# A change to a kernel

A Trainium2 kernel in raw Bass. Each change is traced through the code before it is run; then its result is given, and at the end why.

## The inputs

From the reference program:

~~~python
D_MODEL = 1024
BATCH = 1
SEQ = 256
DEPTH = 2
DEC_BATCH = 8
DEC_SEQ = 16
PAST_LEN = 128
CHUNK = 64
N_META = 16
MIX_WIDTH = D_MODEL
ATTN_WIDTH = MIX_WIDTH // 2
POOL_WIDTH = MIX_WIDTH - ATTN_WIDTH
HEAD_DIM = 64
N_HEADS = ATTN_WIDTH // (2 * HEAD_DIM)
POOL_WINDOWS = (2, 4, 8, 16)
N_POOL_GROUPS = len(POOL_WINDOWS)
POOL_GROUP_WIDTH = POOL_WIDTH // N_POOL_GROUPS
POOL_STATE = max(POOL_WINDOWS) - 1
IN_COLS = 3 * ATTN_WIDTH + POOL_WIDTH
N_EXPERTS = 16
N_EXPERT_GROUPS = 4
EXPERTS_PER_GROUP = N_EXPERTS // N_EXPERT_GROUPS
TOP_K = 2
D_EXPERT = D_MODEL // 2
Q_BLOCK = 128
ALPHA = (2 * DEPTH) ** 0.25
BETA = (8 * DEPTH) ** -0.25
LN_EPS = 1e-5
kernel_name = 'hybrid_stream_diffattn_pool_grouped_moe'
_drawn_inputs = setup_inputs
def setup_inputs(seed: int = 0) -> dict:
    key = jax.random.key(seed)
    ks = jax.random.split(key, 24)
    f32 = jnp.float32
    def nrm(k, shape, scale):
        return jax.random.normal(k, shape, f32) * scale
    v_col_scale = jnp.ones((IN_COLS,), f32).at[2 * ATTN_WIDTH:3 * ATTN_WIDTH].set(BETA)
    return {
        'x_prompt': nrm(ks[0], (BATCH, SEQ, D_MODEL), 1.0),
        'x_sample': nrm(ks[1], (DEC_BATCH, DEC_SEQ, D_MODEL), 1.0),
        'cache_k': nrm(ks[2], (DEPTH, DEC_BATCH, PAST_LEN, N_HEADS, 2 * HEAD_DIM), 1.0),
        'cache_v': nrm(ks[3], (DEPTH, DEC_BATCH, PAST_LEN, N_HEADS, 2 * HEAD_DIM), BETA),
        'state_pool': nrm(ks[4], (DEPTH, DEC_BATCH, POOL_STATE, POOL_WIDTH), 1.0),
        'meta_tokens': nrm(ks[5], (N_META, D_MODEL), 1.0),
        'ln_in_g': 1.0 + nrm(ks[6], (D_MODEL,), 0.05),
        'ln_in_b': nrm(ks[7], (D_MODEL,), 0.02),
        'w_in': nrm(ks[8], (DEPTH, D_MODEL, IN_COLS), D_MODEL ** -0.5) * v_col_scale,
        'lambda_qk': nrm(ks[9], (DEPTH, 4, HEAD_DIM), 0.1),
        'subln_w': 1.0 + nrm(ks[10], (DEPTH, 2 * HEAD_DIM), 0.05),
        'w_pool': nrm(ks[11], (DEPTH, N_POOL_GROUPS, POOL_GROUP_WIDTH, POOL_GROUP_WIDTH), POOL_GROUP_WIDTH ** -0.5),
        'pool_scale': 1.0 + nrm(ks[12], (DEPTH, POOL_WIDTH), 0.1),
        'w_out': nrm(ks[13], (DEPTH, MIX_WIDTH, D_MODEL), MIX_WIDTH ** -0.5 * BETA),
        'ln1_g': 1.0 + nrm(ks[14], (DEPTH, D_MODEL), 0.05),
        'ln1_b': nrm(ks[15], (DEPTH, D_MODEL), 0.02),
        'router_w': nrm(ks[16], (D_MODEL, N_EXPERTS), D_MODEL ** -0.5),
        'router_b': nrm(ks[17], (N_EXPERTS,), 0.01),
        'w_gate': nrm(ks[18], (DEPTH, N_EXPERTS, D_MODEL, D_EXPERT), D_MODEL ** -0.5),
        'w_up': nrm(ks[19], (DEPTH, N_EXPERTS, D_MODEL, D_EXPERT), D_MODEL ** -0.5),
        'w_down': nrm(ks[20], (DEPTH, N_EXPERTS, D_EXPERT, D_MODEL), D_EXPERT ** -0.5 * BETA),
        'ln2_g': 1.0 + nrm(ks[21], (DEPTH, D_MODEL), 0.05),
        'ln2_b': nrm(ks[22], (DEPTH, D_MODEL), 0.02),
    }
def setup_inputs(seed=0):
    import zlib
    import numpy as np
    out = dict(_drawn_inputs(seed))
    spreads = {}
    factors = {}
    for name, (base, spread) in spreads.items():
        noise = np.random.default_rng([zlib.crc32(name.encode()), seed]).standard_normal(out[name].shape)
        drawn = base * np.exp(spread * noise) if base else spread * noise
        out[name] = __import__('jax').numpy.asarray(drawn.astype(out[name].dtype))
    for name, factor in factors.items():
        out[name] = (out[name] * factor).astype(out[name].dtype)
    return out
~~~

## The kernel

This version passes the check below. Parts that the changes do not touch are left out, as marked.

~~~python
from contextlib import ExitStack
import numpy as np
import concourse.bass as bass
from concourse import mybir
F32 = mybir.dt.float32
F32R = mybir.dt.float32r
I32 = mybir.dt.int32
U32 = mybir.dt.uint32
ALU = mybir.AluOpType
ACT = mybir.ActivationFunctionType
X = mybir.AxisListType.X
DEPTH, D, NMETA, SEQ, DB, DS, PAST = 2, 1024, 16, 256, 8, 16, 128
P = 128
KT = D // P
HEADS, HD = 4, 64
AW = HEADS * 2 * HD
NTOK = NMETA + SEQ + DB * DS
TC = [16, 144, 272, 0]
TN = [128, 128, 128, 16]
# ... lines 20 to 22 left out
ALPHA = float((2 * DEPTH) ** 0.25)
# ... lines 24 to 36 left out
C_ID, C_LN, C_HALF, C_EARLY = 0, 128, 128 + 16 * NORMS, 130 + 16 * NORMS
# ... lines 38 to 41 left out
C_SUB, C_SCALE, C_RW, C_RB, C_END = (C_POOL + n for n in (64, 66, 74, 202, 218))
# ... lines 43 to 63 left out
    for col, first, n in ((C_D1, 128, 272), (C_D0, 0, 144)):
# ... lines 65 to 84 left out
def tiles_of(l):
    return range(4) if l + 1 < DEPTH else range(3)
# ... lines 87 to 90 left out
Q_, K_, V_, U_ = range(4)
# ... lines 92 to 124 left out
def program(nc, t, o):
    ctx = ExitStack()
    with ctx:
# ... lines 128 to 132 left out
        def rounded(name, base, first, n):
            return nc.alloc_sbuf_tensor_at(name, [P, n], F32R, offset=start[base] + 4 * first)
        def sem(name):
            return ctx.enter_context(nc.semaphore(name))
        PS = ctx.enter_context(nc.psum_tensor("PS", [P, 8, 512], F32))
        ring = sb("ring", [P, SLOTS, CH])
        H = sb("H", [P, 4, D])
        FT = sb("FT", [P, KT, NTOK])
        QK = sb("QK", [P, 2 * HEADS * NTOK])
        CT = sb("CT", [P, C_END - 0])
        M = sb("M", [P, 7216])
        N = sb("N", [P, 5608])
# ... lines 145 to 147 left out
        cols = sb("cols", [P, DEPTH])
        lam = sb("lam", [P, 8])
        stats = sb("stats", [P, 4, 16])
        gates = sb("gates", [P, 4, 2])
# ... lines 152 to 162 left out
        V = M[:, 4416:6464].rearrange("p (t n) -> p t n", t=4)
# ... lines 164 to 189 left out
        rcp, best, first, pick, psum, total = (N[:, 150 + 2 * i:152 + 2 * i] for i in range(6))
        many = N[:, 162:166]
        where8 = sb("where8", [P, 8], U32)
        rw = CT[:, C_RW:C_RW + KT * NE].rearrange("p (k e) -> p k e", k=KT)
# ... lines 194 to 202 left out
        yb = [a.rearrange("p (k n) -> p k n", k=2) for a in (M[:, 0:2048], M[:, 2048:4096], QK[:, 0:2048],
                                                             N[:, 2816:4864])]
        gb = M[:, 4160:6208].rearrange("p (k n) -> p k n", k=2)
        lq = N[:, 2048:2560].rearrange("p (l n) -> p l n", l=DEPTH)
# ... lines 207 to 210 left out
        us = nc.dram_tensor("us", (DEPTH, DB, DS, AW), F32, kind="Internal").ap()
        landed = [sem(f"slot_landed{s}") for s in range(SLOTS)]
        x_in = [sem(f"x_in{j}") for j in range(4)]
        early_in, consts_in, lq_in, gb_in = sem("early_in"), sem("consts_in"), sem("lq_in"), sem("gb_in")
        ck_in, cv_in = sem("ck_in"), sem("cv_in")
        state_in, wpool_in = sem("state_in"), sem("wpool_in")
        lam_sum, lam_exp, lam_done, qz_zero = sem("lam_sum"), sem("lam_exp"), sem("lam_done"), sem("qz_zero")
        dve_step, pool_step, act_step = sem("dve_step"), sem("pool_step"), sem("act_step")
        ln_var, ln_rstd, z_done, h_done = sem("ln_var"), sem("ln_rstd"), sem("z_done"), sem("h_done")
        hx_ps, hx_dve, hx_act = sem("hx_ps"), sem("hx_dve"), sem("hx_act")
        proj_ps, proj_sb, qz_done = sem("proj_ps"), sem("proj_sb"), sem("qz_done")
        task_ps, task_act, task_dve = sem("task_ps"), sem("task_act"), sem("task_dve")
        score_ps, score_max, exp_done, w_done = sem("score_ps"), sem("score_max"), sem("exp_done"), sem("w_done")
        av_ps, sq_done, rs_done, o_scaled, mix_done = (
            sem("av_ps"), sem("sq_done"), sem("rs_done"), sem("o_scaled"), sem("mix_done"))
        cv_used = sem("cv_used")
        d4_done = sem("d4_done")
        k_out, v_out, u_out, us_out = sem("k_out"), sem("v_out"), sem("u_out"), sem("us_out")
        op_ps, res_done = sem("op_ps"), sem("res_done")
        xs_out = sem("xs_out")
        lg_ps, lg_max, ex_done, mask_done, rank_ps, rank_read = (
            sem("lg_ps"), sem("lg_max"), sem("ex_done"), sem("mask_done"), sem("rank_ps"), sem("rank_read"))
        hot_done, total_ps, idx_in, idx_ps, idx_ready, routed = (
            sem("hot_done"), sem("total_ps"), sem("idx_in"), sem("idx_ps"), sem("idx_ready"), sem("routed"))
        xg_in = [sem(f"xg_in{i}") for i in range(2)]
        xg_zero = sem("xg_zero")
        xt_ps, xt_hi, xt_lo = sem("xt_ps"), sem("xt_hi"), sem("xt_lo")
        up_hi, up_lo, up_used = sem("up_hi"), sem("up_lo"), sem("up_used")
        down_hi, down_lo, down_used = sem("down_hi"), sem("down_lo"), sem("down_used")
        silu_done, hid_done = sem("silu_done"), sem("hid_done")
# ... lines 241 to 247 stand in the diff
        rank_moved = sem("rank_moved")
        pool_past_wait = sem("pool_past_wait")
        block = ctx.enter_context(nc.Block())
        def dense_use(l, rb):
            return l + PAIRS * rb
        def round_use(l, rb, r):
# ... lines 254 to 256 left out
            return ring[:, s, j * SUB:(j + 1) * SUB], w_lo[:, c:c + SUB]
        def z_of(q):
            return Z1 if q in LN1 else Z2
        def order(q):
            return tuple(tiles_of((q - 1) // 2)) if q else (0, 1, 2, 3)
        def ln_count(q, n):
# ... lines 263 to 268 stand in the diff
                n = view.shape[-1]
                sp.dma_start(ring[:, s, :].rearrange("p (k n) -> p k n", n=n), view).then_inc(landed[s], 16)
            def expert(w, l, e):
                return w[l, bass.ds(e, 1), :, :].rearrange("o (k p) n -> p (o k) n", p=P)
            def load_up(l, e, s, E, dense):
                for n, (w, was) in enumerate((("w_gate", dense[0]), ("w_up", dense[1]))):
                    if was is None:
                        sp.wait_ge(up_used, 8 * E - 12 + 4 * n)
                    else:
                        sp.wait_ge(*was)
                    load(s + n, expert(t[w], l, e))
            def load_down(l, e, s, E, was):
                if was is None:
                    sp.wait_ge(down_used, 4 * E - 4)
                else:
                    sp.wait_ge(*was)
                load(s, expert(t["w_down"], l, e))
            def round_(l, E0, first_round):
                d = [(proj_ps, 16 * l + 1 + max(POS[4 * h + c] for c in range(4))) for h in range(HEADS)]
                d += [(op_ps, 4 * l + len(tiles_of(l))), (op_ps, 4 * l + len(tiles_of(l)))]
# ... lines 289 to 297 left out
                with sp.Fori(2, PAIRS) as i:
# ... lines 299 to 305 left out
            sp.dma_start(H[:, 0, :], t["x_prompt"][0, 0:P, :]).then_inc(x_in[0], 16)
            sp.dma_start(H[:, 1, :], t["x_prompt"][0, P:2 * P, :]).then_inc(x_in[1], 16)
            sp.dma_start(H[:, 2, :], t["x_sample"].rearrange("b t n -> (b t) n")).then_inc(x_in[2], 16)
            sp.dma_start(H[0:NMETA, 3, :], t["meta_tokens"]).then_inc(x_in[3], 16)
            for l in range(DEPTH):
# ... lines 311 to 313 left out
                for s in (0, 1, 3, 4, 5, 2) if l > 0 else range(SLOTS):
                    w, c = ("w_in", s) if s < 4 else ("w_out", s - 4)
                    if l > 0 and s == 3:
                        for j in range(4):
                            sp.wait_ge(y_in[j], 16 * l)
                    if l > 0:
                        sp.wait_ge(*last[s])
                    load(s, t[w][l, :, c * 512:(c + 1) * 512].rearrange("(k p) n -> p k n", p=P))
                    if l == 0 and s == 0:
                        for k, row in ((0, t["ln_in_g"]), (1, t["ln_in_b"])):
                            sp.dma_start(gb[:, k, :], row.partition_broadcast(P)).then_inc(gb_in, 16)
                        sp.dma_start(lq.rearrange("p l n -> p (l n)"),
                                     t["lambda_qk"].rearrange("l i d -> (l i d)").partition_broadcast(P)
                                     ).then_inc(lq_in, 16)
                        sp.dma_start(CT[:, C_EARLY:C_END], t["table"][:, C_EARLY:C_END]).then_inc(consts_in, 16)
                round_(l, 16 * rb, True)
                sp.wait_ge(routed, l + 1)
                more = sp.value_load(more_rounds[0:1, 0:1], min_val=0, max_val=3)
                R = more + 1
                with sp.If(more > 0):
# ... lines 334 to 339 stand in the diff
                pe.wait_ge(landed[s], 16 * (use + 1))
            def turn_z(q, n):
                j = order(q)[n]
                pe.wait_ge(z_done, ln_count(q, n))
                if 4 * q + n >= 2:
# ... lines 345 to 358 stand in the diff
                j, q = order(LN1[l])[n], LN1[l]
                pe.wait_ge(hx_dve, 4 * q + n + 1)
                pe.wait_ge(hx_act, 4 * q + n + 1)
                if n >= 2:
                    pe.wait_ge(rank_read, 4 * l + n - 1)
                if n >= 1:
                    pe.wait_ge(ex_done, 4 * l + n)
                for k in range(KT):
                    mm = pe.matmul(PS[0:TN[j], 4, 0:NE], FT[:, k, TC[j]:TC[j] + TN[j]], rw[:, k, :], start=(k == 0),
                                   stop=(k == KT - 1))
                mm.then_inc(lg_ps, 1)
            def rank(l, n):
                tiles = order(LN1[l])
                j = tiles[n]
                pe.wait_ge(ex_done, 4 * l + n + 1)
                pe.wait_ge(mask_done, 4 * l + n)
                for m in range(n):
                    i = tiles[m]
                    pe.matmul(PS[0:TN[j], 4, 64:64 + NE], ones[0:TN[i], 0:TN[j]], mask[0:TN[i], i, :], start=(m == 0),
                              stop=False)
                pe.wait_ge(mask_done, 4 * l + n + 1)
                pe.matmul(PS[0:TN[j], 4, 64:64 + NE], tri[0:TN[j], 0:TN[j]], mask[0:TN[j], j, :], start=(n == 0),
                          stop=True).then_inc(rank_ps, 1)
            def totals(l):
                tiles = order(LN1[l])
                pe.wait_ge(res_done, 4 * l + len(tiles))
                for n, j in enumerate(tiles):
                    mm = pe.matmul(PS[:, 6 * (len(tiles) % 2), 0:NE], ones[0:TN[j], :], mask[0:TN[j], j, :],
                                   start=(n == 0), stop=(n == len(tiles) - 1))
                mm.then_inc(total_ps, 1)
            def index_part(l, n, bank):
                tiles = order(LN1[l])
                j = tiles[n]
                for k in range(2):
                    mm = pe.matmul(PS[:, bank, 0:2 * NE], hot[k][0:TN[j], j, :], vals[0:TN[j], j, k, :],
                                   start=(n == 0 and k == 0), stop=(n == len(tiles) - 1 and k == 1))
# ... lines 395 to 400 left out
            def proj(l, m, use):
# ... lines 402 to 405 left out
                w = ring[:, h, :].rearrange("p (k n) -> p k n", k=KT)
                for k in range(KT):
                    mm = pe.matmul(PS[:, n % 2, 0:NTOK], w[:, k, c * P:(c + 1) * P], FT[:, k, :],
                                   start=(k == 0), stop=(k == KT - 1))
# ... lines 410 to 425 left out
            def rows_turned(l, kind, h):
# ... lines 427 to 429 left out
                for y, x in enumerate((1, 2) if kind == "u" else range(4)):
                    mm = pe.transpose(PS[0:TN[x], bank, y * P:(y + 1) * P], src[:, TC[x]:TC[x] + TN[x]], ident)
# ... lines 432 to 438 left out
            def scores(l, i):
# ... lines 440 to 446 left out
                for m in range(2):
                    r = slice(64 * m, 64 * m + 64)
                    if kind in ("frames1", "frames0"):
                        q0, n = (TC[1], 272) if kind == "frames1" else (TC[0], 144)
# ... lines 451 to 478 left out
            def av(l, i):
# ... lines 480 to 493 left out
                else:
# ... lines 495 to 501 left out
                    pe.sem_inc(cv_used, 1)
# ... lines 503 to 576 left out
            def out_proj(l, use):
                tiles = order(LN1[l])
# ... lines 579 to 610 left out
            def moe_round(l, rb, r):
# ... lines 612 to 642 left out
                def turn_hid(i, par, first):
                    E = 16 * (rb + r) + 2 * i + par
                    pe.wait_ge(hid_done, E + 1)
                    if not first:
# ... lines 647 to 650 left out
                def down(i, par, first):
# ... lines 652 to 654 left out
                    if not first:
                        pe.wait_ge(o_sb, E)
                    for j in range(4):
# ... lines 658 to 660 left out
                        for h in (h_hi, h_lo):
                            for half in range(2):
                                pe.matmul(PS[:, 5 + half, :], h[:, c], w_hi[j][:, half * 512:(half + 1) * 512],
                                          start=(j == 0 and h is h_hi), stop=False)
                        pe.wait_ge(down_lo, 4 * E + j + 1)
                        for half in range(2):
                            mm = pe.matmul(PS[:, 5 + half, :], h_hi[:, c], lo[:, half * 512:(half + 1) * 512],
                                           start=False, stop=(j == 3))
                        mm.then_inc(down_used, 1)
                def pair(i, first, last):
                    up(i, 0, first)
                    turn_x(i, 1)
                    if not first:
                        down(i - 1, 1, False)
                    turn_hid(i, 0, first)
# ... lines 676 to 678 left out
                    down(i, 0, first)
# ... lines 680 to 690 left out
            for l in range(DEPTH):
                if l > 0:
                    for n in range(4):
                        turn_z(LN2[l - 1], n)
                for j in range(4):
                    pe.wait_ge(hx_dve, 4 * LN2[l - 1] + j + 1 if l else j + 1)
                    pe.wait_ge(hx_act, 4 * LN2[l - 1] + j + 1 if l else j + 1)
# ... lines 698 to 701 left out
                moe_round(l, rb, 0)
# ... lines 703 to 705 left out
                with pe.If(more > 0):
                    with pe.Fori(1, R) as r:
                        pe.wait_ge(idx_in, rb + r - l)
                        for n in range(len(order(LN1[l]))):
                            mm = index_part(l, n, 7)
                        mm.then_inc(idx_ps, 1)
                        moe_round(l, rb, r)
                rb = rb + R
        @block.vector
        def _(dve):
            steps = [0]
            def did(ins):
                steps[0] += 1
                ins.then_inc(dve_step, 1)
                return steps[0]
            def after(n):
                dve.wait_ge(dve_step, n)
            def then(ins):
                after(did(ins))
            def ln_front(q, j):
                n = TN[j]
                st = stats[0:n, j, :]
                for half in range(2):
                    c = did(dve.bn_stats(st[:, 6 * half:6 * half + 6], H[0:n, j, half * 512:(half + 1) * 512]))
                after(c)
                then(dve.bn_aggr(st[:, 12:14], st[:, 0:12]))
                dve.tensor_scalar(st[:, 14:15], st[:, 13:14], EPS, None, ALU.add).then_inc(ln_var, 1)
            def ln_z(q, n):
                j = order(q)[n]
                rows = TN[j]
                st = stats[0:rows, j, :]
                dve.wait_ge(ln_rstd, ln_count(q, n))
                if 4 * q + n >= 2:
                    dve.wait_ge(hx_ps, 8 * q + 2 * n - 2)
                dve.tensor_scalar(z_of(q)[n % 2][0:rows], H[0:rows, j, :], st[:, 12:13], st[:, 15:16], ALU.subtract,
                                  ALU.mult).then_inc(z_done, 1)
            def ln_h_gain(q, n):
                j = order(q)[n]
                h = H[0:TN[j], j, :]
                if n == 0:
                    dve.wait_ge(gb_in, 32 * (q + 1))
                if q == LN2[-1]:
                    dve.wait_ge(ln_rstd, ln_count(q, n))
                then(dve.scalar_tensor_tensor(h, h, stats[0:TN[j], j, 12:13], gb[0:TN[j], 0, :], ALU.subtract,
                                              ALU.mult))
            def ln_h_shift(q, n):
                j = order(q)[n]
                h = H[0:TN[j], j, :]
                dve.scalar_tensor_tensor(h, h, stats[0:TN[j], j, 15:16], gb[0:TN[j], 1, :], ALU.mult, ALU.add
# ... lines 755 to 767 stand in the diff
                kind, h = UNITS[l][i]
                x = pr[i % 2]
                dve.wait_ge(score_ps, BASE[l] + i + 1)
                if i >= 2:
                    dve.wait_ge(dve_step, w_read[i - 2])
                sm = small[:, 12 * (i % 4):12 * (i % 4) + 12]
                if kind == "meta":
                    xm = x[0:NMETA].rearrange("p m n -> p (m n)")[:, 0:128].rearrange("p (g n) -> p g n", g=8)
                    mx = small[0:NMETA, 48:56]
                    then(dve.tensor_tensor(xm.rearrange("p (m h) n -> p m (h n)", m=2), PS[0:NMETA, 2:4, 0:64],
                                           CT[0:NMETA, C_DM:C_DM + 128].rearrange("p (m n) -> p m n", m=2), ALU.add))
# ... lines 779 to 783 left out
                then(dve.scalar_tensor_tensor(x[:, :, 0:n], CT[:, col:col + n].unsqueeze(1).broadcast_to([P, 2, n]),
                                              SLOPES[h] / SCALE, PS[:, 2:4, 0:n], ALU.mult, ALU.add))
                then(dve.tensor_reduce(sm[:, 0:2], x[:, :, 0:n], X, ALU.max))
                dve.tensor_scalar(sm[:, 2:4], sm[:, 0:2], -SCALE, None, ALU.mult).then_inc(score_max, 1)
            def back(l, i):
# ... lines 789 to 794 left out
                if kind == "meta":
                    xm = x[0:NMETA].rearrange("p m n -> p (m n)")[:, 0:128].rearrange("p (g n) -> p g n", g=8)
                    s = small[0:NMETA, 56:64]
                    then(dve.tensor_reduce(s, xm, X, ALU.add))
                    then(dve.reciprocal(small[0:NMETA, 64:72], s))
                    x2 = small[0:NMETA, 68:72]
                    then(dve.tensor_scalar(x2, x2, lam[0:NMETA, l:l + 1], None, ALU.mult))
                    then(dve.tensor_tensor(xm, xm, small[0:NMETA, 64:72].unsqueeze(2).broadcast_to([NMETA, 8, NMETA]),
                                           ALU.mult))
                    w_read[i] = did(dve.tensor_tensor(
                        Wt[0:NMETA, 0:64].rearrange("p (h n) -> p h n", h=HEADS), xm[:, 0:4, :], xm[:, 4:8, :],
                        ALU.add))
                else:
                    n = {"frames1": 272, "frames0": 144, "decode": 256}[kind]
                    then(dve.reciprocal(sm[:, 6:8], sm[:, 4:6]))
                    c = did(dve.tensor_scalar(sm[:, 8:9], sm[:, 7:8], lam[:, l:l + 1], None, ALU.mult))
                    c = did(dve.tensor_scalar(Wt[:, 0:n], x[:, 0, 0:n], sm[:, 6:7], None, ALU.mult))
                    after(c)
                    w_read[i] = did(dve.scalar_tensor_tensor(Wt[:, 0:n], x[:, 1, 0:n], sm[:, 8:9], Wt[:, 0:n],
                                                             ALU.mult, ALU.add))
                after(w_read[i])
                dve.sem_inc(w_done, 1)
# ... lines 817 to 840 left out
            def o_scale(l, i):
                dve.wait_ge(rs_done, BASE[l] + i + 1)
                if UNITS[l][i][0] == "meta":
                    bank = 4 + TASK[l]["meta_av", i] % 2
                    c = did(dve.tensor_tensor(Om, PS[0:NMETA, bank, :].rearrange("p (h e) -> p h e", h=HEADS),
                                              rs[0:NMETA, 12:16].unsqueeze(2).broadcast_to([NMETA, HEADS, P]),
                                              ALU.mult))
                    after(c)
                    dve.sem_inc(task_dve, 1)
                    dve.sem_inc(o_scaled, 1)
# ... lines 851 to 853 left out
                dve.tensor_scalar(Osb[i % 2], PS[:, 6 + i % 2, 0:P], rs[:, i:i + 1], None, ALU.mult
# ... lines 855 to 861 left out
            def choose(l, n):
                j = order(LN1[l])[n]
                p = slice(0, TN[j])
# ... lines 865 to 869 left out
                then(dve.scalar_tensor_tensor(sel[p], e, rcp[p, 0:1], rb_[p], ALU.mult, ALU.add))
                s4 = sel[p].rearrange("p (g e) -> p g e", g=NG)
                c = did(dve.tensor_tensor(pairs6[p, :, 0:3], s4[:, :, 0:3], s4[:, :, 1:4], ALU.add))
                c = did(dve.tensor_tensor(pairs6[p, :, 3:5], s4[:, :, 0:2], s4[:, :, 2:4], ALU.add))
                c = did(dve.tensor_tensor(pairs6[p, :, 5:6], s4[:, :, 0:1], s4[:, :, 3:4], ALU.add))
# ... lines 875 to 877 left out
                then(dve.scalar_tensor_tensor(tied[p], score[p], best[p, 0:1], CT[p, C_PG:C_PG + NG], ALU.is_ge,
                                              ALU.mult))
                then(dve.tensor_reduce(first[p, 0:1], tied[p], X, ALU.max))
                then(dve.tensor_scalar(pen[p], tied[p], first[p, 0:1], NEG, ALU.not_equal, ALU.mult))
# ... lines 882 to 888 left out
                dve.tensor_tensor(mask[p, j, :], oh[p, j, 0, :], oh[p, j, 1, :], ALU.add).then_inc(mask_done, 1)
# ... lines 890 to 902 left out
            def seat(l, n):
# ... lines 904 to 909 left out
                dve.sem_inc(rank_read, 1)
# ... lines 911 to 915 left out
            def index(rb, r, bank):
                dve.wait_ge(idx_ps, rb + r + 1)
                dve.tensor_scalar(idx[:, :, :], PS[:, bank, 0:2 * NE].rearrange("p (k e) -> p k e", k=2), FAR, None,
                                  ALU.add).then_inc(idx_ready, 1)
            def count_rounds(l):
                tiles = order(LN1[l])
# ... lines 922 to 942 left out
            def moe_round(l, rb, r):
# ... lines 944 to 962 left out
                def gated(i, par):
# ... lines 964 to 966 left out
                    dve.tensor_tensor(hid, hid, PS[:, 1, :], ALU.mult).then_inc(hid_done, 1)
# ... lines 968 to 971 left out
                def pair(i, first, last):
# ... lines 973 to 977 left out
                    if not first:
                        split_down(i - 1, 1, range(3))
                    gated(i, 0)
                    if not first:
# ... lines 982 to 1014 left out
            for l in range(DEPTH):
                then(dve.tensor_tensor(l4[:, l, 0:4:2, :], l4[:, l, 0:4:2, :], l4[:, l, 1:4:2, :], ALU.mult))
                last = dve.tensor_reduce(lam[:, 2 + 2 * l:4 + 2 * l], l4[:, l, 0:4:2, :], X, ALU.add)
                last.then_inc(lam_sum, 1)
            for n in range(4):
                ln_h_gain(0, n)
                ln_h_shift(0, n)
            dve.wait_ge(consts_in, 16)
            dve.wait_ge(lam_exp, 1)
            for l in range(DEPTH):
                then(dve.tensor_tensor(lam[:, l:l + 1], lam[:, 3 + 2 * l:4 + 2 * l], lam[:, 2 + 2 * l:3 + 2 * l],
                                       ALU.subtract))
                then(dve.tensor_scalar(lam[:, l:l + 1], lam[:, l:l + 1], -LAM_INIT[l], None, ALU.add))
                then(dve.tensor_scalar(cols[:, l:l + 1], CT[:, C_SUB + l:C_SUB + l + 1], 1.0 - LAM_INIT[l], None,
                                       ALU.mult))
            rb = 0
            for l in range(DEPTH):
# ... lines 1032 to 1047 left out
                q = LN1[l]
                tiles = order(q)
                for n, j in enumerate(tiles):
                    rows = TN[j]
                    dve.wait_ge(op_ps, 4 * l + n + 1)
                    b = 6 * (n % 2)
                    c = did(dve.scalar_tensor_tensor(H[0:rows, j, :], H[0:rows, j, :], ALPHA,
                                                     PS[0:rows, b:b + 2, :].rearrange("p k n -> p (k n)"), ALU.mult,
                                                     ALU.add))
                    after(c)
                    dve.sem_inc(res_done, 1)
# ... lines 1059 to 1062 left out
                    ln_h_gain(q, n)
                    if n + 1 < len(tiles):
                        ln_h_shift(q, n)
# ... lines 1066 to 1068 left out
                    if n + 1 == len(tiles):
                        ln_h_shift(q, n)
                    choose(l, n)
                    if n + 1 < len(tiles):
                        share(l, n)
                seat(l, len(tiles) - 1)
                index(rb, 0, 5)
                count_rounds(l)
                share(l, len(tiles) - 1)
                moe_round(l, rb, 0)
# ... lines 1079 to 1081 left out
                with dve.If(more > 0):
                    with dve.Fori(1, R) as r:
                        reseat(l, rb, r)
                        moe_round(l, rb, r)
                rb = rb + R
                q = LN2[l]
                tiles = tiles_of(l)
# ... lines 1089 to 1110 stand in the diff
                    for j in tiles:
                        ln_h_gain(q, j)
                        ln_h_shift(q, j)
        @block.scalar
        def _(act):
            def load_gb(q, g, b):
                for k, row in ((0, g), (1, b)):
                    act.dma_start(gb[:, k, :], row.partition_broadcast(P)).then_inc(gb_in, 16)
            def load_ck(l, h):
                if h > 0:
                    act.wait_ge(task_ps, TASK_BASE[l] + TASK[l]["past", h - 1] + 1)
                act.dma_start(M[:, 0:1024], t["cache_k"][l, h]).then_inc(ck_in, 16)
            def load_cv(l, h):
                if h > 0:
                    act.wait_ge(cv_used, HEADS * l + h)
# ... lines 1126 to 1136 stand in the diff
                y = yb[j][0:TN[j], 0, :]
                act.wait_ge(y_in[j], 16 * (l + 1))
                act.activation(y, y, ACT.Copy, scale=gates[0:TN[j], j, 0:1]).then_inc(y_scaled, 1)
            def proj(l, m):
                h, c, n = m // 4, m % 4, POS[m]
                act.wait_ge(proj_ps, 16 * l + n + 1)
                if c == V_ and h > 0:
                    act.wait_ge(task_ps, TASK_BASE[l] + TASK[l]["v", h - 1] + 1)
                dst = {Q_: qT[:, h, :], K_: kT[:, h, :], V_: vT, U_: D4[:, h, :]}[c]
                act.activation(dst, PS[:, n % 2, 0:NTOK], ACT.Copy).then_inc(proj_sb, 1)
# ... lines 1147 to 1150 left out
            def state_kept(l):
                bank, _ = task(l, "state", 0)
                act.activation(stT, PS[:, bank, 0:480].rearrange("p (g n) -> p g n", g=4),
                               ACT.Copy).then_inc(task_act, 1)
            def k_rows(l, h):
# ... lines 1156 to 1158 left out
                act.activation(kout[:, 0:3, :], PS[:, bank, 0:384].rearrange("p (t e) -> p t e", t=3), ACT.Copy)
                act.activation(kout[0:NMETA, 3, :], PS[0:NMETA, bank, 384:512], ACT.Copy).then_inc(task_act, 1)
# ... lines 1161 to 1166 left out
            def v_rows(l, h):
                bank, done = task(l, "v", h)
                dst = V[:, :, h * P:(h + 1) * P]
                act.activation(dst[:, 0:3, :], PS[:, bank, 0:384].rearrange("p (t e) -> p t e", t=3), ACT.Copy)
                act.activation(dst[0:NMETA, 3, :], PS[0:NMETA, bank, 384:512], ACT.Copy).then_inc(task_act, 1)
# ... lines 1172 to 1179 left out
            def u_rows(l, g):
# ... lines 1181 to 1183 left out
                else:
                    act.wait_ge(h_done, ln_count(LN2[l - 1], 3) if l else ln_count(0, 3))
                act.activation(uout, PS[:, bank, 0:256].rearrange("p (t e) -> p t e", t=2),
                               ACT.Copy).then_inc(task_act, 1)
# ... lines 1188 to 1192 left out
            def pooled(l, g):
                bank, _ = task(l, "pm", g)
                act.activation(D4[:, g, :], PS[:, bank, 0:NTOK], ACT.Copy,
                               scale=CT[:, C_SCALE + 4 * l + g:C_SCALE + 4 * l + g + 1]).then_inc(task_act, 1)
            def exps(l, i):
# ... lines 1198 to 1200 left out
                if kind == "meta":
                    xm = x[0:NMETA].rearrange("p m n -> p (m n)")[:, 0:128]
                    act.activation(xm, xm, ACT.Exp, scale=SCALE).then_inc(exp_done, 1)
# ... lines 1204 to 1206 left out
                for m in range(2):
                    last = act.activation(x[:, m, 0:n], x[:, m, 0:n], ACT.Exp, bias=sm[:, 2 + m:3 + m], scale=SCALE,
                                          accum_out=sm[:, 4 + m:5 + m])
                last.then_inc(exp_done, 1)
            def squared(l, i):
                if UNITS[l][i][0] == "meta":
                    bank, _ = task(l, "meta_av", i)
                    for g in range(HEADS):
                        last = act.activation(N[0:NMETA, P * g:P * g + P], PS[0:NMETA, bank, g * P:(g + 1) * P], ACT.Square,
                                              scale=P ** -0.5, accum_out=ssq[0:NMETA, 12 + g:13 + g])
                else:
                    act.wait_ge(av_ps, 12 * l + i + 1)
                    last = act.activation(squares, PS[:, 6 + i % 2, 0:P], ACT.Square, scale=P ** -0.5,
                                          accum_out=ssq[:, i:i + 1])
                last.then_inc(sq_done, 1)
            def mixed(l, i):
                kind, h = UNITS[l][i]
                bank, _ = task(l, "o", i)
                if kind == "meta":
                    last = act.activation(OT[:, :, 0:NMETA], PS[:, bank, 0:64].rearrange("p (h q) -> p h q", h=HEADS),
                                          ACT.Copy, scale=cols[:, l:l + 1])
                else:
                    c = {"frames0": TC[0], "frames1": TC[1], "decode": DEC}[kind]
                    last = act.activation(OT[:, h, c:c + P], PS[:, bank, 0:P], ACT.Copy, scale=cols[:, l:l + 1])
                last.then_inc(task_act, 1)
                act.wait_ge(task_act, emptied(l, TASK[l]["o", i])[1])
                act.sem_inc(mix_done, 1)
            def moe_round(l, rb, r):
                base = round_use(l, rb, r)
                E0 = 16 * (rb + r)
                def turned(i, par):
                    E = E0 + 2 * i + par
                    act.wait_ge(xt_ps, E + 1)
                    act.activation(x_hi[par][:, :].rearrange("p (b n) -> p b n", b=2), PS[:, 2:4, :], ACT.Copy
                                   ).then_inc(xt_hi, 1)
                def split_up(i, par, n, js):
                    E = E0 + 2 * i + par
                    for j in js:
# ... lines 1245 to 1252 left out
                        act.activation(w_hi[j][:, :], quarter(3 * par + n, j)[0], ACT.Copy).then_inc(up_hi, 1)
                def split_down(i, par, js, last=False):
                    E = E0 + 2 * i + par
                    for j in js:
# ... lines 1257 to 1262 left out
                        act.activation(w_hi[j][:, :], quarter(5 if par == 0 else 2, j)[0], ACT.Copy).then_inc(down_hi, 1)
# ... lines 1264 to 1267 left out
                def hid_turned(i, par):
                    E = E0 + 2 * i + par
                    act.wait_ge(ht_ps, E + 1)
                    act.activation(h_hi[:, :], PS[:, 4, :], ACT.Copy).then_inc(ht_hi, 1)
                def result(i, par):
# ... lines 1273 to 1276 left out
                    act.activation(ob[par].rearrange("p (b n) -> p b n", b=2), PS[:, 5:7, :], ACT.Copy
                                   ).then_inc(o_sb, 1)
                def pair(i, first, last):
                    split_up(i, 0, 0, range(3))
                    if not first:
# ... lines 1282 to 1286 left out
                    if not first:
# ... lines 1288 to 1291 left out
                    if not first:
# ... lines 1293 to 1314 left out
            for l in range(DEPTH):
# ... lines 1316 to 1319 left out
                for m in CHUNKS_AT[-1]:
                    proj(l, m)
                    if l == 0 and POS[m] == 0:
                        act.wait_ge(lam_sum, DEPTH)
# ... lines 1324 to 1355 left out
                load_gb(LN1[l], t["ln1_g"][l], t["ln1_b"][l])
                mixed(l, 11)
                for n, j in enumerate(order(LN1[l])):
                    turned_h(LN1[l], n)
                    if l == 0 and n == 0:
                        mixed(l, 12)
                    p = slice(0, TN[j])
# ... lines 1363 to 1366 left out
                moe_round(l, rb, 0)
# ... lines 1368 to 1370 left out
                with act.If(more > 0):
                    with act.Fori(1, R) as r:
                        moe_round(l, rb, r)
                rb = rb + R
                act.wait_ge(round_closed, rb)
                tiles = tiles_of(l)
                for j in tiles:
# ... lines 1378 to 1387 stand in the diff
                    act.wait_ge(comb, 4 * (l + 1))
            act.wait_ge(k_out, 48 * 4 * DEPTH)
            act.wait_ge(v_out, 48 * DEPTH)
            act.wait_ge(u_out, 128 * DEPTH)
            act.wait_ge(us_out, 16 * DEPTH)
        @block.gpsimd
        def _(pool):
            steps = [0]
            def then(ins):
                steps[0] += 1
                ins.then_inc(pool_step, 1)
                pool.wait_ge(pool_step, steps[0])
            half = CT[:, C_HALF:C_HALF + 1]
            def ln_power(q, n):
                p = slice(0, TN[order(q)[n]])
                j = order(q)[n]
# ... lines 1404 to 1409 stand in the diff
                if 4 * l + g > 0:
                    pool.wait_ge(d4_done, 4 * l + g)
                pool.memset(ue[:, 0:STATE], 0.0)
                pool.tensor_copy(ue[:, STATE:EXT], D4[:, g, 0:NMETA + SEQ])
                if g == 0:
                    pool.wait_ge(task_act, emptied(l, TASK[l]["state", 0])[1])
# ... lines 1416 to 1419 left out
                for n in range(g + 1):
                    dst = (wa, wb)[n % 2]
                    lo += s
                    then(pool.tensor_tensor(dst[:, lo:EW], src[:, lo:EW], src[:, lo - s:EW - s], ALU.add))
                    src, s = dst, 2 * s
            def pooling_means(l, g):
                dec = ue[:, EXT:EW].rearrange("p (b n) -> p b n", b=DB)
                win = (wa, wb)[g % 2]
                then(pool.tensor_tensor(win[:, STATE:STATE + NMETA], win[:, STATE:STATE + NMETA],
                                        CT[:, C_POOL + NMETA * g:C_POOL + NMETA * (g + 1)], ALU.mult))
                then(pool.tensor_scalar(win[:, STATE:EW], win[:, STATE:EW], 1.0 / WINDOWS[g], 0.0, ALU.mult, ALU.add))
# ... lines 1431 to 1435 left out
            def rms_power(l, i):
# ... lines 1437 to 1439 left out
                then(pool.tensor_scalar(rs[p, c], ssq[p, c], EPS, 0.0, ALU.add, ALU.add))
                pool.tensor_tensor(rs[p, c], rs[p, c], half[p, 0:1].broadcast_to([p.stop, n]), ALU.pow
                                   ).then_inc(rs_done, 1)
            last_row, last_result = pool.to_reg(NTOK - 1), pool.to_reg(2 * NTOK - 1)
            def gather(e):
                pool.indirect_dma_start(xg[e % 2], None, xs, bass.IndirectOffsetOnAxis(ap=idx[:, 0, e:e + 1], axis=0),
                                        bounds_check=last_row, oob_is_err=False).then_inc(xg_in[e % 2], 16)
            def rows_out(l, n):
# ... lines 1448 to 1454 stand in the diff
                gather(0)
                gather(1)
                for e in (2, 3):
# ... lines 1458 to 1463 stand in the diff
                        pool.sem_inc(pool_past_wait, 1)
                        gather(e + 4)
                    pool.wait_ge(o_sb, E0 + e + 1)
                    pool.sem_inc(pool_past_wait, 1)
                    pool.indirect_dma_start(ys, bass.IndirectOffsetOnAxis(ap=idx[:, 1, e:e + 1], axis=0), ob[e % 2],
                                            None, bounds_check=last_result, oob_is_err=False
                                            ).then_inc(scat[e % 2], 16)
                for par in range(2):
                    pool.wait_ge(scat[par], 16 * PAIRS * (rb + r + 1))
                pool.sem_inc(round_closed, 1)
# ... lines 1474 to 1478 left out
            for l in range(DEPTH):
# ... lines 1480 to 1490 left out
                tiles = order(LN1[l])
                for n in range(len(tiles)):
                    ln_power(LN1[l], n)
                    if n == 0:
                        pool.wait_ge(cv_used, HEADS * (l + 1))
                        pool.memset(M[:, 0:2048], 0.0).then_inc(xg_zero, 1)
                    if n >= 1:
                        rows_out(l, n - 1)
# ... lines 1499 to 1522 stand in the diff
         ("new_k_prompt", (DEPTH, 1, NMETA + SEQ, HEADS, 2 * HD)), ("new_v_prompt", (DEPTH, 1, NMETA + SEQ, HEADS, 2 * HD)),
         ("new_pool_prompt", (DEPTH, 1, STATE, AW)),
         ("new_k_sample", (DEPTH, DB, DS, HEADS, 2 * HD)), ("new_v_sample", (DEPTH, DB, DS, HEADS, 2 * HD)),
         ("new_pool_sample", (DEPTH, DB, STATE, AW))]
def layout(inputs):
    w, ck, cv = (np.asarray(inputs[n]) for n in ("w_in", "cache_k", "cache_v"))
    return {
        "table": table(inputs),
        "w_in": np.ascontiguousarray(w.reshape(DEPTH, D, 4, HEADS, P).transpose(0, 1, 3, 2, 4)).reshape(w.shape),
        "cache_k": np.ascontiguousarray(ck.transpose(0, 3, 4, 1, 2)).reshape(DEPTH, HEADS, P, DB * PAST),
        "cache_v": np.ascontiguousarray(cv.transpose(0, 3, 2, 1, 4)).reshape(DEPTH, HEADS, PAST, DB * P),
# ... lines 1534 to 1550 left out
~~~

## The check

Each version is built for the chip and then run in the instruction-level simulator with its race detector on. The run must end, and the outputs must be finite and agree with the reference within bounds. A version can fail by a data race, a semaphore race, a deadlock, NaN or inf, wrong values, a read of memory that it has not written, or a refusal by the build. The simulator fills memory that was never written with NaN and refuses most reads of bytes that still belong to an earlier tile.

## Change 1, to the kernel above

~~~diff
--- before.py
+++ after.py
@@ -241,7 +241,8 @@
         ht_ps, ht_hi, ht_lo, o_sb = sem("ht_ps"), sem("ht_hi"), sem("ht_lo"), sem("o_sb")
         scat = [sem(f"scattered{i}") for i in range(2)]
         round_closed = sem("round_closed")
-        y_scaled = sem("y_scaled")
+        y_scaled, y_added, h_gained, h_normed, h_scaled = (
+            sem("y_scaled"), sem("y_added"), sem("h_gained"), sem("h_normed"), sem("h_scaled"))
         y_in = [sem(f"y_in{i}") for i in range(4)]
         comb = sem("combined")
         y_out = sem("y_out")
@@ -263,6 +264,11 @@
             return sum(len(order(p)) for p in range(q)) + n + 1
         LN1 = [1, 3]
         LN2 = [2, 4]
+        DVE_TURNS = [4, 4, 1, 4]
+        def turned_at(q, n, k):
+            if q == LN2[0]:
+                return 2 + 3 * (n % 2) + (k + 3) // 4, (k + 3) % 4 * P if k else 0
+            return (2 if q in LN1 else 2 + 2 * (n % 2)) + k // 4, k % 4 * P
         @block.sync
         def _(sp):
             def load(s, view):
@@ -334,6 +340,11 @@
                     with sp.Fori(1, R) as r:
                         round_(l, 16 * (rb + r), False)
                 rb = rb + R
+            for j in tiles_of(DEPTH - 1):
+                dst = o["y_prompt"][0, P * j:P * (j + 1), :] if j < 2 else o["y_sample"].rearrange("b t n -> (b t) n")
+                sp.wait_ge(h_done, ln_count(LN2[-1], j))
+                sp.dma_start(dst, H[:, j, :]).then_inc(y_out, 16)
+            sp.wait_ge(y_out, 48)
         @block.tensor
         def _(pe):
             def chunk(s, use):
@@ -345,14 +356,13 @@
                     pe.wait_ge(hx_dve, 4 * q + n - 1)
                     pe.wait_ge(hx_act, 4 * q + n - 1)
                 z = z_of(q)[n % 2]
-                for half in range(2):
-                    bank = 2 + half if q in LN1 else 2 + 2 * (n % 2) + half
-                    if q in LN1 and n >= 1:
-                        pe.wait_ge(hx_dve, 4 * q + n)
-                        pe.wait_ge(hx_act, 4 * q + n)
-                    for k in range(4):
-                        mm = pe.transpose(PS[:, bank, k * P:k * P + TN[j]],
-                                          z[0:TN[j], (4 * half + k) * P:(4 * half + k + 1) * P],
+                if q in LN1 and n >= 1:
+                    pe.wait_ge(hx_dve, 4 * q + n)
+                    pe.wait_ge(hx_act, 4 * q + n)
+                for ks in (range(DVE_TURNS[q]), range(DVE_TURNS[q], KT)):
+                    for k in ks:
+                        bank, at = turned_at(q, n, k)
+                        mm = pe.transpose(PS[:, bank, at:at + TN[j]], z[0:TN[j], k * P:(k + 1) * P],
                                           ident[0:TN[j], 0:TN[j]])
                     mm.then_inc(hx_ps, 1)
             def logits(l, n):
@@ -755,13 +765,13 @@
                                          ).then_inc(h_done, 1)
             def turned_h(q, n):
                 j = order(q)[n]
-                bank = 2 if q in LN1 else 2 + 2 * (n % 2)
                 dve.wait_ge(hx_ps, 8 * q + 2 * n + 1)
                 if q == 0 and n == 0:
                     dve.wait_ge(early_in, 16)
-                for k in range(4):
+                for k in range(DVE_TURNS[q]):
                     c = C_LN + 16 * q + k
-                    last = dve.tensor_scalar(FT[:, k, TC[j]:TC[j] + TN[j]], PS[:, bank, k * P:k * P + TN[j]],
+                    bank, at = turned_at(q, n, k)
+                    last = dve.tensor_scalar(FT[:, k, TC[j]:TC[j] + TN[j]], PS[:, bank, at:at + TN[j]],
                                              CT[:, c:c + 1], CT[:, c + KT:c + KT + 1], ALU.mult, ALU.add)
                 last.then_inc(hx_dve, 1)
             def front(l, i):
@@ -1089,22 +1099,30 @@
                 for j in tiles:
                     n = TN[j]
                     y = yb[j][0:n]
-                    dve.wait_ge(y_scaled, 4 * l + j + 1)
-                    then(dve.scalar_tensor_tensor(y[:, 0, :], y[:, 1, :], gates[0:n, j, 1:2], y[:, 0, :], ALU.mult,
-                                                  ALU.add))
-                    c = did(dve.scalar_tensor_tensor(H[0:n, j, :], H[0:n, j, :], ALPHA, y[:, 0, :], ALU.mult, ALU.add))
+                    h = H[0:n, j, :]
+                    if j == 0:
+                        dve.wait_ge(h_scaled, l + 1)
+                        dve.wait_ge(y_scaled, 4 * l + 1)
+                        then(dve.tensor_tensor(h, h, y[:, 0, :], ALU.add))
+                    else:
+                        dve.wait_ge(y_added, 3 * l + j)
+                    c = did(dve.scalar_tensor_tensor(h, y[:, 1, :], gates[0:n, j, 1:2], h, ALU.mult, ALU.add))
                     after(c)
                     dve.sem_inc(comb, 1)
                     ln_front(q, j)
                     if l + 1 == DEPTH:
-                        ln_h_gain(q, j)
-                        ln_h_shift(q, j)
+                        if j >= 1:
+                            ln_h_gain(q, j - 1)
+                            dve.sem_inc(h_gained, 1)
                     else:
                         if j >= 1:
                             ln_z(q, j - 1)
                         if j >= 2:
                             turned_h(q, j - 2)
-                if l + 1 < DEPTH:
+                if l + 1 == DEPTH:
+                    ln_h_gain(q, 2)
+                    ln_h_shift(q, 2)
+                else:
                     ln_z(q, 3)
                     turned_h(q, 2)
                     turned_h(q, 3)
@@ -1126,11 +1144,11 @@
                 act.dma_start(M[:, 1024:2048], t["cache_v"][l, h]).then_inc(cv_in, 16)
             def turned_h(q, n):
                 j = order(q)[n]
-                bank = 3 if q in LN1 else 3 + 2 * (n % 2)
                 act.wait_ge(hx_ps, 8 * q + 2 * n + 2)
-                for k in range(4, KT):
+                for k in range(DVE_TURNS[q], KT):
                     c = C_LN + 16 * q + k
-                    last = act.activation(FT[:, k, TC[j]:TC[j] + TN[j]], PS[:, bank, (k - 4) * P:(k - 4) * P + TN[j]],
+                    bank, at = turned_at(q, n, k)
+                    last = act.activation(FT[:, k, TC[j]:TC[j] + TN[j]], PS[:, bank, at:at + TN[j]],
                                           ACT.Identity, bias=CT[:, c + KT:c + KT + 1], scale=CT[:, c:c + 1])
                 last.then_inc(hx_act, 1)
             def scale_y(l, j):
@@ -1378,10 +1396,14 @@
                     act.dma_start(yb[j][0:TN[j]],
                                   ys.rearrange("(k r) n -> k r n", k=2)[:, P * j:P * j + TN[j], :]
                                   .rearrange("k r n -> r k n")).then_inc(y_in[j], 16)
-                    if j == 0:
-                        load_gb(LN2[l], t["ln2_g"][l], t["ln2_b"][l])
+                load_gb(LN2[l], t["ln2_g"][l], t["ln2_b"][l])
                 for j in tiles:
                     scale_y(l, j)
+                if l + 1 == DEPTH:
+                    for j in range(2):
+                        act.wait_ge(h_gained, j + 1)
+                        act.activation(H[:, j, :], H[:, j, :], ACT.Copy, scale=stats[:, j, 15:16]
+                                       ).then_inc(h_normed, 1)
                 if l + 1 < DEPTH:
                     for j in tiles:
                         turned_h(LN2[l], j)
@@ -1404,6 +1426,20 @@
                 pool.wait_ge(ln_var, ln_count(q, n))
                 pool.tensor_tensor(stats[p, j, 15:16], stats[p, j, 14:15], half[p, 0:1], ALU.pow
                                    ).then_inc(ln_rstd, 1)
+            def h_prepared(l):
+                for j in tiles_of(l):
+                    h = H[0:TN[j], j, :]
+                    last = pool.tensor_scalar(h, h, ALPHA, 0.0, ALU.mult, ALU.add)
+                last.then_inc(h_scaled, 1)
+            def y_summed(l, j):
+                h = H[0:TN[j], j, :]
+                pool.wait_ge(h_scaled, l + 1)
+                pool.wait_ge(y_scaled, 4 * l + j + 1)
+                pool.tensor_tensor(h, h, yb[j][0:TN[j], 0, :], ALU.add).then_inc(y_added, 1)
+            def h_shifted(q, n):
+                h = H[:, n, :]
+                pool.wait_ge(h_normed, n + 1)
+                pool.tensor_tensor(h, h, gb[:, 1, :], ALU.add).then_inc(h_done, 1)
             def pooling_sums(l, g):
                 pool.wait_ge(proj_sb, 16 * l + POS[chunk_of(U_, g)] + 1)
                 dec = ue[:, EXT:EW].rearrange("p (b n) -> p b n", b=DB)
@@ -1448,7 +1484,7 @@
                 j = order(LN1[l])[n]
                 pool.wait_ge(h_done, ln_count(LN1[l], n))
                 pool.dma_start(xs[P * j:P * j + TN[j], :], H[0:TN[j], j, :]).then_inc(xs_out, 16)
-            def moe_round(l, rb, r):
+            def moe_round(l, rb, r, first):
                 E0 = 16 * (rb + r)
                 pool.wait_ge(idx_ready, rb + r + 1)
                 pool.sem_inc(pool_past_wait, 1)
@@ -1458,6 +1494,8 @@
                     pool.wait_ge(xt_ps, E0 + e - 1)
                     pool.sem_inc(pool_past_wait, 1)
                     gather(e)
+                if first:
+                    h_prepared(l)
                 for e in range(NE):
                     if e + 4 < NE:
                         pool.wait_ge(xt_ps, E0 + e + 3)
@@ -1499,24 +1537,22 @@
                 rows_out(l, len(tiles) - 1)
                 pool.wait_ge(xg_zero, l + 1)
                 pool.wait_ge(xs_out, 64 * l + 16 * len(tiles_of(l)))
-                moe_round(l, rb, 0)
+                moe_round(l, rb, 0, True)
                 pool.wait_ge(routed, l + 1)
                 more = pool.value_load(more_rounds[0:1, 0:1], min_val=0, max_val=3)
                 R = more + 1
                 with pool.If(more > 0):
                     with pool.Fori(1, R) as r:
-                        moe_round(l, rb, r)
+                        moe_round(l, rb, r, False)
                 rb = rb + R
                 q = LN2[l]
                 tiles = tiles_of(l)
                 for j in tiles:
+                    if j + 1 < len(tiles):
+                        y_summed(l, j + 1)
                     ln_power(q, j)
-                    if l + 1 == DEPTH:
-                        dst = o["y_prompt"][0, P * j:P * (j + 1), :] if j < 2 else o["y_sample"].rearrange(
-                            "b t n -> (b t) n")
-                        pool.wait_ge(h_done, ln_count(q, j))
-                        pool.dma_start(dst, H[:, j, :]).then_inc(y_out, 16)
-            pool.wait_ge(y_out, 48)
+                    if l + 1 == DEPTH and j >= 1:
+                        h_shifted(q, j - 1)
 _INS = ["x_prompt", "x_sample", "cache_k", "cache_v", "state_pool", "meta_tokens", "ln_in_g", "ln_in_b", "w_in",
         "lambda_qk", "w_pool", "w_out", "ln1_g", "ln1_b", "w_gate", "w_up", "w_down", "ln2_g", "ln2_b"]
 _OUTS = [("y_prompt", (1, SEQ, D)), ("y_sample", (DB, DS, D)),
~~~

### Trace

1. Hunks in order.
   - Semaphores `y_added, h_gained, h_normed, h_scaled` are new.
   - `DVE_TURNS` and `turned_at` give the PSUM bank and column of transposed z chunks.
   - Sync gains the output loop: waits on `h_done`, DMAs from H, and `y_out`.
   - `turn_z` uses `turned_at` in two groups, each incrementing `hx_ps`.
   - Vector `turned_h` handles `DVE_TURNS[q]` chunks.
   - The Vector LN2 loop adds y0 only for j=0, waits `y_added` otherwise, and in the last layer hands tiles 0 and 1 on through `h_gained`.
   - Scalar `turned_h` takes the remaining chunks; `load_gb` moves after the y loads; scaling of H tiles 0 and 1 increments `h_normed`.
   - Pool gains `h_prepared`, `y_summed` and `h_shifted`; `moe_round` takes `first`; its output DMAs are gone.

2. Do the `turned_at` banks overlap between engines?
   - For q=2, n even: k=0 gives bank 2, column 0. k=1..4 gives (4..7)//4=1, so bank 3, columns 0..384. k=5..7 gives bank 4, columns 0, 128, 256.
   - For n odd the banks are 5, 6, 7.
   - Vector reads k=0 (bank 2 or 5) and Scalar the other two, so they never share a bank.
   - The first group increments `hx_ps` after k=0 and the second after k=7, in different banks, so Vector can read during the second group.
   - Tile n=2 returns to banks 2..4 behind `hx_dve` and `hx_act` >= 4*2+2-1 = 9, which is tile 0's read.
   - For q in LN1 the banks are 2 and 3, as before, and the hoisted waits precede both groups. For q=0 the formula is 2+2*(n%2)+k//4, the old one.
   - `DVE_TURNS` has four entries; q=4 is never turned, since the turning branch runs only for `l + 1 < DEPTH`. No index fault.

3. Banks 6 and 7 are new for LN2[0]. Is a round's reader still there?
   - Bank 6 is last read by Scalar's `PS[:, 5:7, :]`, ending in `o_sb`.
   - Pool waits `o_sb` for every expert before `round_closed`; Scalar waits that before the y loads; z follows from those.
   - Bank 7 belongs to `index_part` in later rounds, whose copy `idx_ready` gates those rounds.
   - Layer 1's projections wait all four `hx_dve` and `hx_act` counts, so later TensorE writes follow these reads.

4. Does `h_prepared` scale H while something still needs the unscaled rows?
   - `rows_out` reads H by DMA. The Pool waits `xs_out` at 64*l+16*len(tiles): 64 for l=0, 112 for l=1, before `moe_round`, so those DMAs have landed.
   - `rows_out` also waited `h_done` per tile, so Vector's shift is complete.
   - It runs only with `True`, once per layer. Only the last instruction increments `h_scaled`; each Pool core takes its instructions in order and the instruction completes when all eight signal, so the earlier tiles are covered. SBUF operands with immediates are legal there.

5. The combination, by counts.
   - Layer 0: Scalar raises `y_scaled` to 1..4. Pool runs `y_summed(0,1)`, `ln_power`, `y_summed(0,2)`, and so on, raising `y_added` to 1..3. Vector waits 3*0+j = 1, 2, 3.
   - Layer 1: `y_scaled` waits are 5..7; `y_added` waits are 4 and 5, and Pool supplies two more.
   - The sum alpha*h + g0*y0 + g1*y1 is unchanged apart from order.
   - `comb` follows Vector's wait on `y_added`, so Pool's reads of yb are ordered before Scalar's next-layer loads. Pool waits `ln_power(q,0)` only after `y_summed` of tile 1, and tile 0 needs no Pool sum, so no cycle arises.

6. Does the moved `load_gb` starve a reader?
   - LN2[1] is q=4; `ln_h_gain(4,0)` waits `gb_in` >= 160. Five loads of 32 supply 160.
   - The Pool's read of `gb[:, 1, :]` follows `h_normed`, which follows `h_gained`, which follows that wait.
   - The `stats[:, j, 15:16]` scale read by Scalar is also covered: `ln_h_gain` waits `ln_rstd` first for q=4.

7. Last-layer tail by engine.
   - Vector: combine 0, front 0; combine 1, front 1, gain 0, `h_gained`=1; combine 2, front 2, gain 1, `h_gained`=2; gain 2; shift 2, which does `then_inc(h_done, 1)`.
   - Scalar: waits `h_gained` 1, scales tile 0; waits 2, scales tile 1.
   - Pool: `y_summed` 1, power 0; `y_summed` 2, power 1, `h_shifted(4,0)` with `h_done`; power 2, `h_shifted(4,1)` with `h_done`.
   - No deadlock: power 2 needs only front 2, and `h_shifted(4,0)` needs only gain 0, which needs power 0.

8. Now `h_done` has two incrementing engines. What does each sync wait prove?
   - ln_count(4,0) = 4+4+4+3+1 = 16, then 17 and 18.
   - Wait 16: can Vector's shift 2 supply it before tile 0 is shifted? Gain 2 waits `ln_rstd` of power 2, and power 2 stands after `h_shifted(4,0)` in Pool's in-order queue. Tile 0 is therefore ahead of Vector's increment, and 16 holds.
   - Wait 17, meant for tile 1: `h_shifted(4,1)` stands after power 2. Vector's shift 2 needs power 2 but nothing from `h_shifted(4,1)`. Vector has no wait on `h_normed` or on the Pool's shift, and the Pool's last shift has no wait on Vector's. Either may supply 17.

9. Is the bad order likely?
   - After gain 1, Vector runs gain 2 and shift 2, each about (1024+151)/0.96, near 1.2 us, so near 2.5 us.
   - The other chain is Scalar's scaling of 1024 elements, about 1.1 us, then a two-input Pool add of about 2.6 cycles per element, 2.2 us: 3.3 us or more.
   - Vector likely increments first. Sync passes 17 on tile 2's completion and issues `dma_start(dst, H[:, 1, :])` while the Pool is still adding the shift. That is also unordered data access, but it stems from the ambiguous count.

10. Does any printed line close it? Sync waits only on `h_done` between output DMAs. The removed Pool code waited on `h_done` when only Vector incremented it. No closing line exists.

11. Weighing: banks, y counts, gains and gb order hold. The fault is the `h_done` wait at 17, which either of two unordered increments, by Vector for tile 2 or by the Pool for tile 1, can meet. The ambiguity exists on every schedule and precedes the DMA read, so a semaphore race is the expected first report, with a data race on H tile 1 as second choice.

Verdict before the run: it fails with a semaphore race (chance of passing: 5 in 100).

### Result

The version failed with a semaphore race.

~~~text
SemaphoreRace: SP (I-644) waits for semaphore $128 h_done >= 17, which can be met by Pool (I-12684) (incremented it to 17) and also by DVE (I-8827) (incremented it to 18): on hardware the wait may pass after either.
~~~

## Trying a fix

Step 8 found this: SP's `h_done >= 17` can be met by Pool's I-12684, tile 1's shift, or by DVE's I-8827, tile 2's shift. A repair must give the Pool's two shifts their own count; `h_done` then ends at 16 for tile 2.

~~~diff
--- before.py
+++ after.py
@@ -242,6 +242,6 @@
         scat = [sem(f"scattered{i}") for i in range(2)]
         round_closed = sem("round_closed")
-        y_scaled, y_added, h_gained, h_normed, h_scaled = (
-            sem("y_scaled"), sem("y_added"), sem("h_gained"), sem("h_normed"), sem("h_scaled"))
+        y_scaled, y_added, h_gained, h_normed, h_scaled, y_ready = (
+            sem("y_scaled"), sem("y_added"), sem("h_gained"), sem("h_normed"), sem("h_scaled"), sem("y_ready"))
         y_in = [sem(f"y_in{i}") for i in range(4)]
         comb = sem("combined")
@@ -343,5 +343,8 @@
             for j in tiles_of(DEPTH - 1):
                 dst = o["y_prompt"][0, P * j:P * (j + 1), :] if j < 2 else o["y_sample"].rearrange("b t n -> (b t) n")
-                sp.wait_ge(h_done, ln_count(LN2[-1], j))
+                if j < 2:
+                    sp.wait_ge(y_ready, j + 1)
+                else:
+                    sp.wait_ge(h_done, ln_count(LN2[-1], 0))
                 sp.dma_start(dst, H[:, j, :]).then_inc(y_out, 16)
             sp.wait_ge(y_out, 48)
@@ -1440,5 +1443,5 @@
                 h = H[:, n, :]
                 pool.wait_ge(h_normed, n + 1)
-                pool.tensor_tensor(h, h, gb[:, 1, :], ALU.add).then_inc(h_done, 1)
+                pool.tensor_tensor(h, h, gb[:, 1, :], ALU.add).then_inc(y_ready, 1)
             def pooling_sums(l, g):
                 pool.wait_ge(proj_sb, 16 * l + POS[chunk_of(U_, g)] + 1)
~~~

Only the Pool raises `y_ready`, to 1 and 2 in tile order, and only Vector raises `h_done`, to 15 before the tail and 16 at tile 2's shift. Each SP wait therefore names one producer and orders its output DMA after the last write of that tile. One extra semaphore is a small risk; a second fault hidden behind the first report is the larger one, but the other counts balance. Chance of passing: 88 in 100.

The patched version passed the check.

The run confirms that separate counts end the race, and the check found no second fault behind it; the patched version was not run on a chip. The patch cures the fault: each output wait has increments of one engine only. It adds no order between Vector and the Pool, so their overlap at the tail and every part of the change stay, at the price of one semaphore. The try's "must give the Pool's two shifts their own count" goes too far: a wait that holds Vector's shift of tile 2 until the Pool has shifted tile 1 would also end the race, but it would add order between the two engines.

## Why change 1 failed

The rule behind the message is that, where every increment is 1 as here, an increment which a wait does not count must be ordered after the wait or after the increments that the wait counts. Vector's increment for tile 2 is ordered after neither. Before the change every increment of `h_done` came from Vector, in program order, so each count named one tile.

A chip could store a wrong tile. If Vector finishes first, sync may store `H[:, 1, :]` while Pool's addition is unfinished. The engines are ordered only by semaphores, and the code has no other wait there. The failing version was not run on a chip.

The trace in hindsight. Step 8 decided it: the wait for 16 is protected and the wait for 17 is not.

Step 9 is wrong in "Vector likely increments first". It started Vector's chain after gain 1, but gain 2 also waits for power 2, which follows `h_shifted(4,0)` on Pool. From power 2 on, Vector needs at least two operations of about 1.22 us, 2.45 us in all. Pool needs one addition, about 2.6 × 1024 / 1.2 = 2.2 us, once Scalar has raised `h_normed` to 2, so these estimates do not settle the order. In the run Pool reached 17 first. The ambiguity stands either way.

Step 3 partly rests on left-out round code. The patched version keeps the banks, `h_prepared`, the y sums and the `load_gb` placement, and it passed, so the check found no fault in the parts that steps 2 to 6 examine.

To carry over. When a change moves some of a semaphore's increments to another engine, list for each waited value every increment that could supply it, and check that each one not meant for it is ordered after those that are, or after the wait. Here the first value was ordered through `ln_power`, and the next was not.
